# A change to a kernel

A Trainium2 kernel in Tile. Each change is traced through the code before it is run; then its result is given, and at the end why.

## The inputs

From the reference program:

~~~python
D_MODEL = 1024
BATCH = 1
SEQ = 1024
DEPTH = 1
DA_HEADS = 4
DA_HEAD_DIM = 64
DA_V_DIM = 2 * DA_HEAD_DIM
DA_QK_WIDTH = DA_HEADS * 2 * DA_HEAD_DIM
DA_WIDTH = DA_HEADS * DA_V_DIM
Q_BLOCK = 128
HB_HEADS = 4
HB_HEAD_DIM = 64
HB_WIDTH = HB_HEADS * HB_HEAD_DIM
MAX_NEG_LOGIT = 80.0
GC_HEADS = 4
GC_KEY_DIM = 32
GC_VAL_DIM = 64
GC_KEY_WIDTH = GC_HEADS * GC_KEY_DIM
GC_WIDTH = GC_HEADS * GC_VAL_DIM
GC_GATE_RANK = 16
GC_GATE_NORMALIZER = 16.0
CHUNK = 64
N_BRANCH = 3
D_FF = 4 * D_MODEL
N_MOD = 6
EPS = 1e-6
IN_SIZES = (DA_QK_WIDTH, DA_QK_WIDTH, DA_WIDTH,
            HB_WIDTH, HB_WIDTH, HB_WIDTH, HB_WIDTH, HB_WIDTH,
            GC_KEY_WIDTH, GC_KEY_WIDTH, GC_WIDTH, GC_WIDTH,
            GC_GATE_RANK, GC_GATE_RANK,
            N_BRANCH * D_MODEL)
D_IN = (2 * DA_QK_WIDTH + DA_WIDTH + 5 * HB_WIDTH + 2 * GC_KEY_WIDTH + 2 * GC_WIDTH
        + 2 * GC_GATE_RANK + N_BRANCH * D_MODEL)
DEPTH_2 = 2
HEAD_DIM = 64
ROPE_THETA = 500000.0
GRID_W = 64
def setup_inputs(seed=0):
    out = dict(first_inputs(seed))
    for name, value in second_inputs(seed + 1).items():
        if name != "x":
            out[name + "_2"] = value
    return out
def setup_inputs(seed=0):
    import zlib
    import numpy as np
    out = dict(_drawn_inputs(seed))
    spreads = {}
    factors = {'diff_subln_g': 4.325,
     'hgrn_norm_g': 4.165,
     'gla_gate_b': 4.848,
     'gla_norm_g': 4.706,
     'norm_mix_2': 2.85,
     'even_gmlp_norm_2': 4.384,
     'even_b_spatial_2': 4.292,
     'odd_cq_norm_2': 8.0,
     'odd_ckv_norm_2': 8.0,
     'odd_dq_norm_2': 8.0,
     'odd_dk_norm_2': 8.0,
     'final_norm_2': 2.837}
    for name, (base, spread) in spreads.items():
        noise = np.random.default_rng([zlib.crc32(name.encode()), seed]).standard_normal(out[name].shape)
        drawn = base * np.exp(spread * noise) if base else spread * noise
        out[name] = __import__('jax').numpy.asarray(drawn.astype(out[name].dtype))
    for name, factor in factors.items():
        out[name] = (out[name] * factor).astype(out[name].dtype)
    return out
~~~

## The kernel

This version passes the check below. Parts that the changes do not touch are left out, as marked.

~~~python
from contextlib import ExitStack, contextmanager
import concourse.bass as bass
import concourse.tile as tile
from concourse import mybir
F32 = mybir.dt.float32
FR = mybir.dt.float32r
BF = mybir.dt.bfloat16
I32 = mybir.dt.int32
U32 = mybir.dt.uint32
AF = mybir.ActivationFunctionType
ALU = mybir.AluOpType
AX = mybir.AxisListType
PSUM = bass.MemoryType.PSUM
DRAM = bass.MemoryType.DRAM
EPS = 1e-6
NT = 8
KD = 8
def dap(ap, offset, dims):
    return bass.AP(tensor=ap.tensor, offset=ap.offset + offset, ap=[list(d) for d in dims])
class Kern:
# ... lines 21 to 25 left out
    def setup(self, ctx):
        nc, tc, a = self.nc, self.tc, self.a
        self.const = ctx.enter_context(tc.tile_pool(name="const", bufs=1))
# ... lines 29 to 32 left out
        self.wp = ctx.enter_context(tc.tile_pool(name="wp", bufs=2))
        self.W = (self.wp, 2, 2)
        self.dram = ctx.enter_context(tc.tile_pool(name="dram", bufs=1, space=DRAM))
# ... lines 36 to 38 left out
        self.ident = c.tile([128, 128], F32, name="ident")
        nc.vector.tensor_scalar(self.ident, jp, 0.0, None, op0=ALU.is_equal)
# ... lines 41 to 44 left out
    def exp_ln_table(self):
        from concourse.act_sets import SETS
        i = [t.name for t in SETS].index("natural_log_exp_and_others")
        self.tc.keep_in_program_order(self.nc.scalar.add_instruction(mybir.InstLoadActFuncSet(
            name=self.nc.get_next_instruction_name(), act_func_set_id=i, ins=[], outs=[])))
    def mm(self, name="mm"):
        return self.psmm.tile([128, 2, 512], F32, name=name, tag="mm")
    def mb(self, name="mb"):
        if self.pss:
            return self.pss.tile([128, 512], F32, name=name, tag="s", bufs=3)
        return self.mm(name)[:, 0, :]
# ... lines 56 to 60 left out
    def tp(self, name="tp"):
        return self.pstp.tile([128, 4, 128], F32, name=name, tag="tp")
    def po(self, name="po"):
        return self.pso.tile([128, 512], F32, name=name, tag="po")
    def pj(self, name="pj"):
        return self.pspj.tile([128, 512], F32, name=name, tag="pj")
# ... lines 67 to 82 left out
        raw = pool.tile([128, 1024], F32, name="wraw", tag="wraw", bufs=nr)
# ... lines 84 to 88 left out
        hi = hl.tile([128, 1024], FR, name="whi", tag="whi", bufs=nh)
# ... lines 90 to 100 left out
    def w256(self, w, c0, W=None):
        r = []
        for g in range(2):
            r += self.parts(self.whalf(self.wsrc(w, 512 * g, 4, c0, 256), W=W), 256)
        return r
    def row(self, src, n, name, pool, bufs=None, off=0):
        kw = {} if bufs is None else {"bufs": bufs}
        t = pool.tile([128, n], F32, name=name, tag=name, **kw)
        self.nc.sync.dma_start(t, dap(src, off, [[0, 128], [1, n]]))
        return t
# ... lines 111 to 119 left out
    def rstd(self, ss, n, out):
        nc = self.nc
        v = self.const.tile(list(ss.shape), F32, name="rsv", tag="rsv%d" % ss.shape[1], bufs=2)
        s = self.const.tile(list(ss.shape), F32, name="rss", tag="rss%d" % ss.shape[1], bufs=2)
        nc.vector.tensor_scalar(v, ss, 1.0 / n, EPS, op0=ALU.mult, op1=ALU.add)
        nc.scalar.activation(s, v, AF.Ln)
        nc.scalar.activation(s, s, AF.Exp, scale=-0.5)
        nc.vector.scalar_tensor_tensor(v, v, -0.5, s, op0=ALU.mult, op1=ALU.mult)
        nc.vector.tensor_tensor(v, v, s, op=ALU.mult)
        nc.vector.scalar_tensor_tensor(out, v, 1.5, s, op0=ALU.add, op1=ALU.mult)
# ... lines 130 to 134 left out
        st = pool.tile([128, 2], F32, name="nst", tag="nst", bufs=4)
# ... lines 136 to 157 left out
        st = self.const.tile([128, 2 * n], F32, name="nst", tag="nst%d" % n, bufs=2)
# ... lines 159 to 165 left out
    def cols_T(self, xs, hT, t0, g, sh, pool, by_class=False):
# ... lines 167 to 205 left out
    def proj_T(self, wl, hT, out, h, k0=0):
        for k, w in enumerate(wl):
            self.mm3(out, w, [x[:, k0 + k, h * 512:(h + 1) * 512] for x in hT], k == 0, k == len(wl) - 1)
    def proj_T2(self, wl, hT, k0=0):
# ... lines 210 to 213 left out
    def proj_N(self, wl, hT, t, out, k0=0):
        for k, w in enumerate(wl):
            self.mm3(out, [x[:, k0 + k, t * 128:(t + 1) * 128] for x in hT], w, k == 0, k == len(wl) - 1)
    def proj_N2(self, wl, hT, evac, ps, k0=0):
        for t2 in range(4):
            p = ps()
            for u in range(2):
                self.proj_N(wl, hT, 2 * t2 + u, p[:, u * 256:(u + 1) * 256], k0)
            evac(t2, p.rearrange("p (u m) -> p u m", u=2))
# ... lines 223 to 254 left out
    def ada_sums(self, s, pool, tag, bufs, acc=None):
# ... lines 256 to 279 left out
    def q_stack(self, src, pb, dst, scale=1.0):
# ... lines 281 to 285 left out
    def k_stack(self, src, pb, kh, kl, both=True):
# ... lines 287 to 304 left out
    def p_transpose(self, e, pt, qi, sp=None):
# ... lines 306 to 318 left out
    def branch_a(self, hT, oa, first):
        nc, tc, a = self.nc, self.tc, self.a
        W = a["w_in"]
        with ExitStack() as ctx:
# ... lines 323 to 343 left out
            for hp in range(2):
# ... lines 345 to 347 left out
                for h in (2 * hp, 2 * hp + 1):
                    Q = [sp.tile([128, 1024], FR, name="daq%d" % i, tag="daq%d" % i) for i in range(2)]
# ... lines 350 to 360 left out
    def diff_head(self, sp, Q, KK, V, tab, nlam, ones, gcol, oa, h):
        nc = self.nc
        for qr in range(4):
# ... lines 364 to 368 left out
                st = sp.tile([128, 6], F32, name="dst", tag="dst", bufs=4)
# ... lines 370 to 392 left out
            sq = sp.tile([128, 256], F32, name="dsq", tag="dsq")
# ... lines 394 to 402 left out
        nc.scalar.activation(out, ss, AF.Ln, scale=1.0 / n, bias=self.eps)
# ... lines 404 to 421 left out
    def softplus_neg_abs(self, z, sp, bias=None):
# ... lines 423 to 439 left out
    def scan_group(self, sp, q, kf, kb, cf, cb, V, nh, escale, out):
# ... lines 441 to 482 left out
        for d, (k, cum, e) in enumerate(((kf, cf, 127), (kb, cb, 0))):
# ... lines 484 to 498 left out
            order = list(range(8)) if d == 0 else list(range(7, -1, -1))
# ... lines 500 to 529 left out
    def head_norm_gate(self, sp, p, gcol, gate, dst, row):
        nc = self.nc
        sq = sp.tile([128, 1024], F32, name="xq", tag="xq", bufs=2)
        rs = sp.tile([128, 1024], F32, name="xk", tag="xk", bufs=2)
        nc.scalar.activation(sq, p, AF.Square)
        for h in range(2):
            ps = self.po()
            nc.tensor.matmul(ps, self.bones, sq[:, h * 512:(h + 1) * 512], start=True, stop=True)
            self.rstd_wide(ps, 64, rs[:, h * 512:(h + 1) * 512])
        nc.vector.scalar_tensor_tensor(sq, p, gcol, rs, op0=ALU.mult, op1=ALU.mult)
        nc.gpsimd.tensor_tensor(sq, sq, gate, op=ALU.mult)
# ... lines 541 to 543 left out
    def branch_b(self, pD, vD, dst):
        nc, tc, a = self.nc, self.tc, self.a
        def load(t, k, i):
            r = 256 * k + 128 * i
            nc.sync.dma_start(t, pD[r:r + 128, :])
            return t
        with tc.tile_pool(name="hb", bufs=1) as sp:
# ... lines 551 to 557 left out
            V = sp.tile([128, 8, 256], F32, name="hv")
            self.load_V(vD, V)
            for i in range(2):
                q = sp.tile([128, 1024], F32, name="hq", tag="hq")
                sg = sp.tile([128, 1024], F32, name="hg", tag="hg")
# ... lines 563 to 586 left out
    def branch_c(self, pD, vD, dst, mid):
        nc, tc, a = self.nc, self.tc, self.a
        with tc.tile_pool(name="gc", bufs=1) as sp:
# ... lines 590 to 615 left out
            V = sp.tile([128, 8, 256], F32, name="gv")
            self.load_V(vD, V)
            sD = self.dram.tile([256, 1024], F32, name="sD")
            for j in range(2):
                sg = sp.tile([128, 1024], F32, name="gg", tag="gg")
# ... lines 621 to 626 left out
            def out(j, p):
                sg = sp.tile([128, 1024], F32, name="gg", tag="gg")
# ... lines 629 to 631 left out
    def load_T(self, src, T, rows=range(8)):
# ... lines 633 to 651 left out
    def store_cols(self, hT, dst, c0, sp, W, m=128):
        nc = self.nc
        wl = self.parts(self.whalf(self.wsrc(self.a["w_in"], 0, 8, c0, m), W=W), m, n=8)
# ... lines 655 to 660 left out
    def store_rows(self, hT, dst, c0, sp, W):
        nc = self.nc
        wl = self.w256(self.a["w_in"], c0, W)
        s = sp.tile([128, 1024], F32, name="gst", tag="gst", bufs=2)
        def evac(t2, p):
            if t2 == 2:
                s2.append(sp.tile([128, 1024], F32, name="gst", tag="gst", bufs=2))
# ... lines 668 to 676 left out
    def merge_ab(self, oT, gD, mD, sp, sf):
        nc = self.nc
        for j in range(8):
            wl = self.parts(self.whalf(self.up("w_up_a", 4, j), self.up("w_up_b", 2, j)), 128, n=6)
# ... lines 681 to 699 left out
    def merge_c(self, oT, gD, mD, mT, sp):
        nc = self.nc
        for j in range(8):
            wl = self.parts(self.whalf(self.up("w_up_c", 2, j)), 128, n=2)
# ... lines 704 to 712 left out
    def out_proj(self, T, w, xin, xout, gt, sp, fin, n, W):
        nc = self.nc
        X = []
        self.exp_ln_table()
        ws = [self.w256(w, 0, W)]
        for t2 in range(4):
# ... lines 719 to 739 left out
        st = sp.tile([128, 2 * n], F32, name="nst", tag="nst", bufs=4)
# ... lines 741 to 746 left out
    def mlp(self, hT, Y, sp, W2, gt, xin, last):
# ... lines 748 to 761 left out
        for b in range(16):
# ... lines 763 to 765 left out
            wl = [self.whalf(self.wsrc(w2, b * 256 + i * 128, 1, 0, 1024), W=W2) for i in range(2)]
# ... lines 767 to 790 left out
    def norm_mod(self, xin, gname, hT, sp, weights):
        nc, a = self.nc, self.a
        X = [[sp.tile([128, 1024], F32, name=n, tag=n, bufs=4) for n in ("xt", "xn")] for _ in range(NT)]
# ... lines 794 to 802 left out
        def row(x):
            p = self.mm()
            for h in range(2):
                nc.tensor.matmul(p[:, h, :], ones, x[:, h * 512:(h + 1) * 512], start=True, stop=True)
            return p.rearrange("p a b -> p (a b)")
        self.ada_sums(1, sp, "wad", 15, acc[1])
        nc.scalar.activation(sh, row(acc[2]), AF.Copy)
        nc.vector.scalar_tensor_tensor(G, row(acc[1]), 1.0, sh, op0=ALU.add, op1=ALU.mult)
# ... lines 811 to 833 left out
    def mlp_tail(self, Y, fg, x2, g2, h, sp):
        nc = self.nc
        T = []
# ... lines 837 to 859 left out
    def attn_head(self, sp, scores, V, dst, row, exp_scale, tab=None):
        nc = self.nc
        for qr in range(4):
            pt = self.pt_tiles(sp, 3 if tab is None else 2)
            rc = sp.tile([128, 2], F32, name="arc", tag="arc", bufs=2)
            for qi in range(2):
                t = qr * 2 + qi
                st = sp.tile([128, 2], F32, name="ast", tag="ast", bufs=4)
                p = self.mm("ps")
# ... lines 869 to 876 left out
                else:
                    nc.vector.tensor_reduce(out=st[:, 0:1], in_=pv, axis=AX.X, op=ALU.min)
# ... lines 879 to 884 left out
            for k in range(8):
                v = V(k)
# ... lines 887 to 889 left out
            for qi in range(2):
                nc.tensor.transpose(po[0:64, 256 + 128 * qi:384 + 128 * qi], rc[:, qi:qi + 1].to_broadcast([128, 64]),
                                    self.ident)
            t = sp.tile([64, 2, 256], F32, name="fo", tag="fo", bufs=1)
            nc.scalar.activation(t[:, 0, :], po[64:128, :256], AF.Copy)
            nc.scalar.activation(t[:, 1, :], po[0:64, 256:512], AF.Copy)
# ... lines 896 to 898 left out
            nc.sync.dma_start(dst[row:row + 64, qr * 256:(qr + 1) * 256], t)
    def rope_N(self, sp, x1, x2, cos, sin, pool=False, free=None):
        eng = self.nc.gpsimd if pool else self.nc.vector
        s = list(x1.shape)
# ... lines 903 to 914 left out
    def pair_stacks(self, x, kind, T, scale=1.0, ps=None, by_class=False, gs=range(2)):
        nc = self.nc
        for g in gs:
            p = (ps or self.tp)()
            for t in range(4):
                nc.tensor.transpose(p[:, t, :], x(4 * g + t), self.ident)
            pv = p.rearrange("p a b -> p (a b)")
            sl = slice(g * 512, (g + 1) * 512)
            for i in range(2):
                if kind == "q":
                    self.q_stack(pv[64 * i:64 * i + 64], 64 * i, T[i][:, sl], scale)
                else:
                    src, kk = pv[64 * i:64 * i + 64], [y[:, sl] for y in T[i]]
                    if by_class:
                        src = src.rearrange("p (t c j) -> p c t j", t=4, c=4)
                        kk = [y.rearrange("p (c g t j) -> p g c t j", c=4, g=2, t=4)[:, g] for y in T[i]]
                    self.k_stack(src, 64 * i, *kk, not by_class)
    def band_table(self, tab, sp):
        nc = self.nc
        for g in range(2):
            o = tab[:, 960 * g:960 * g + 960]
            ab, c = [sp.tile([128, 960], F32, name="bt%d" % i, tag="Q", bufs=3) for i in range(2)]
            di, m = [sp.tile([128, 960], I32, name="bi%d" % i, tag="K%d" % i, bufs=3) for i in range(2)]
            nc.gpsimd.iota(di, pattern=[[-1, 960]], base=896 - 960 * g, channel_multiplier=1)
            nc.vector.tensor_copy(ab, di)
            nc.vector.scalar_tensor_tensor(ab, ab, -1.0, ab, op0=ALU.mult, op1=ALU.max)
            nc.vector.tensor_scalar(m, di, 15, None, op0=ALU.bitwise_and)
            nc.vector.tensor_scalar(c, m, 0.0, None, op0=ALU.is_equal)
            nc.vector.tensor_scalar(m, di, 3, None, op0=ALU.bitwise_and)
            nc.vector.tensor_scalar(o, m, 0.0, None, op0=ALU.is_equal)
            nc.vector.scalar_tensor_tensor(o, ab, 256.0, o, op0=ALU.is_le, op1=ALU.mult)
            nc.vector.tensor_tensor(c, c, o, op=ALU.add)
            nc.vector.scalar_tensor_tensor(c, ab, 64.0, c, op0=ALU.is_le, op1=ALU.add)
            nc.vector.tensor_scalar(o, c, 0.0, 1.0e30, op0=ALU.is_equal, op1=ALU.mult)
            nc.vector.tensor_scalar(ab, c, 2.0, -0.6931471805599453, op0=ALU.is_equal, op1=ALU.mult)
# ... lines 950 to 1010 stand in the diff
        for i in range(2):
            t = s1.tile([128, NT, 8], F32, name="ecs%d" % i)
            for c in range(4):
                nc.sync.dma_start(t[32 * c:32 * c + 32], dap(a["rope_even"], i * 8192 + 8 * c,
                                                             [[32, 32], [1024, NT], [1, 8]]))
            cs.append(t[:, :, None, :].to_broadcast([128, NT, 4, 8]))
        def values(h):
            vc = s2.tile([128, 8, 128], FR, name="vc", tag="vc", bufs=2)
            va = s2.tile([128, 9, 128], FR, name="va", tag="va", bufs=2)
            o, D = h % 4 * 128, vD[h // 4]
            nc.sync.dma_start(vc.bitcast(F32), dap(D, o, [[512, 128], [128 * 512, 8], [1, 128]]))
            for c in range(4):
                d = va[32 * c:32 * c + 32].bitcast(F32)
                nc.sync.dma_start(d[:, 1:8, :], dap(D, o + (c * 256 + 16) * 512, [[512, 32], [32 * 512, 7], [1, 128]]))
                nc.sync.dma_start(d[:, 0:9:8, :], dap(D, o + c * 256 * 512, [[512, 32], [224 * 512, 2], [1, 128]]))
            return vc, va
        made = []
        rests = [[s1.tile([128, 1024], FR, name="kl%d%d" % (i, j)) for j in range(2)] for i in range(2)]
        for r in rests:
            for j in range(2):
                nc.gpsimd.memset(r[j][64 - 64 * j:128 - 64 * j].bitcast(F32), 0.0)
        ps = lambda: self.pj().rearrange("p (a b) -> p a b", a=4)
        def stacks(pair):
            Q, K, kl, x, wl, p = [], [], [], [], [], []
            made.append((Q, K, kl))
            def project(j):
                i, u = divmod(j, 2)
                if j == 0:
                    for g in range(2):
                        hq = self.whalf(*[self.wsrc(w, 512 * g + 128 * k, 1, 128 * pair + c, 128)
                                          for k in range(4) for c in (0, 768)])
                        wl.extend(self.parts(hq, 256))
                if j % 4 == 0:
                    x.append(s1.tile([128, 4, 2, 128], F32, name="eqk", tag="eqk", bufs=2))
                if u == 0:
                    p.append(self.pj())
                self.proj_N(wl, hT, 2 * i + u, p[0][:, u * 256:(u + 1) * 256])
# ... lines 1048 to 1050 left out
                nc.scalar.activation(y.rearrange("p t a b -> p (t a b)"), p.pop(), AF.Copy)
                if i % 2:
                    y = x[-1].rearrange("p t a (h c) -> p t (a h) c", h=2)
                    self.rope_N(s1, y[:, :, :, 0:8], y[:, :, :, 8:16], *[z[:, 2 * i - 2:2 * i + 2] for z in cs], pool=True)
            def queries(g):
                if not g:
                    Q.extend(s1.tile([128, 1024], FR, name="Q%d" % i, tag="Q", bufs=3) for i in range(2))
                self.pair_stacks(lambda t: x[g][:, t % 4, 0, :], "q", Q, -0.125, ps, True, [g])
            def keys(g):
                if not g:
                    K.extend(s1.tile([128, 1024], FR, name="K%d" % i, tag="K", bufs=3) for i in range(2))
                    kl.extend(rests[pair % 2])
                self.pair_stacks(lambda t: x[g][:, t % 4, 1, :], "k", list(zip(K, kl)), 1.0, ps, True, [g])
            return [lambda f=f, i=i: f(i) for f, n in ((project, 8), (queries, 2), (keys, 2)) for i in range(n)]
        vD = [self.dram.tile([1024, 512], F32, name="vD%d" % i) for i in range(3)]
        def v_steps(q):
            wl, ps = [], []
            def part(j):
                i, u = divmod(j, 2)
                if j == 0:
                    wl.extend(self.w256(w, 1536 + 256 * q, None if q else W2))
                if u == 0:
                    ps.append(self.mb())
                self.proj_N(wl, hT, 2 * i + u, ps[0][:, u * 256:(u + 1) * 256])
                if u == 0:
                    return
                p = ps.pop()
                v = s1.tile([128, 2, 4, 128], FR, name="vs", tag="vs")
                self.split_into(p.rearrange("p (u h d) -> p u h d", u=2, h=4), v[:, :, :, 0:64], v[:, :, :, 64:128])
                for c in range(4):
# ... lines 1081 to 1099 stand in the diff
        step(-1)
        s2 = between()
        tab = s2.tile([128, 1152], F32, name="tab")
        nc.sync.dma_start(tab, a["even_bands"])
        place = s2.tile([128, 4, 128], F32, name="place")
        nc.sync.dma_start(place, a["even_place"])
        part = s2.tile([128, NT], F32, name="part")
        nc.sync.dma_start(part, a["even_part"])
        te = nc.tensor
        def near(p, t, q, KK):
            st, sd = (0, 16) if t == 0 else (208, 16) if t == 7 else (32 * t - 16, 32)
# ... lines 1111 to 1123 left out
        def turned(e, order):
            p = self.tp("pt")
            for y, (t, k) in enumerate(order):
                te.transpose(p[:, y, :], e[:, t, 128 * k:128 * k + 128], self.ident)
            return p
        def parts():
            return [s2.tile([128, 4, 128], FR, name="P%d" % i, tag="P%d" % i, bufs=3) for i in range(2)]
        def fold(po, o, b):
            x, y = [p.rearrange("p (x y j) -> p x y j", j=32, x=o.shape[1]) for p in (po[0:64, :], po[64:128, :])]
            if b:
                x, y = y, x
            nc.scalar.activation(o, y, AF.Copy)
            nc.vector.tensor_tensor(o, x, o, op=ALU.add)
        def attn(h, Q, K, kl, before):
            KK = (K, kl)
# ... lines 1139 to 1141 left out
            sA, sB = [s2.tile([128, 2, 8], F32, name=n, tag="st", bufs=4) for n in ("sA", "sB")]
            Qc = s2.tile([128, 1024], FR, name="Qc", tag="Qc")
            nc.gpsimd.tensor_scalar(Qc.rearrange("p (c t j) -> p t c j", c=4, t=NT),
                                    Q.bitcast(F32).rearrange("p (t c j) -> p t c j", c=4, t=NT), 1.0, 0.0,
                                    op0=ALU.mult, op1=ALU.add)
            def weights(scores, q, t, st):
                e = s2.tile([128, 2, 256], F32, name="e", tag="e", bufs=4)
                p = self.mb("ps").rearrange("p (a b) -> p a b", a=2)
# ... lines 1150 to 1157 left out
            for u in range(2):
                po = bank(u)
                for m in range(2):
                    t = 4 * u + 2 * m
                    P = parts()
                    self.split_into(turned(weights(near, Q, t, sA), ((0, 0), (0, 1), (1, 0), (1, 1))), *P)
# ... lines 1164 to 1171 left out
            for u in range(2):
                po = bank(u)
                for c in range(2):
                    P = parts()
# ... lines 1176 to 1183 left out
            def factors():
                p = self.tp("px")
# ... lines 1186 to 1207 left out
            def join(u):
                r = f[0]
                if not u:
                    f.append(s2.tile([64, 8, 128], F32, name="oO", tag="oO"))
# ... lines 1212 to 1229 left out
        for h in range(12):
            if h == 11:
                last()
            Q, K, kl = made[h // 2]
# ... lines 1234 to 1240 left out
        wr = self.const.tile([128, 8, 16], F32, name="wr", tag="wr")
        nc.sync.dma_start(wr, dap(a["moe_w_router_2"], i * 16384, [[16, 128], [2048, 8], [1, 16]]))
        nc.vector.tensor_tensor(wr, wr, gc[:, :, None].to_broadcast([128, 8, 16]), op=ALU.mult)
        st = sp.tile([128, NT, 4], F32, name="nst")
# ... lines 1245 to 1274 left out
        for nm, shape, d in (("same_expert", [2, 128], BF), ("bit_pairs", [15, 4], I32), ("one_to_128", [128], BF),
                             ("token", [3 * NT], BF)):
# ... lines 1277 to 1287 left out
        at = ta("at", [128])
# ... lines 1289 to 1323 left out
        slot = ta("slot", [NT, 16], BF)
        nc.vector.tensor_copy(slot, p[:, 0, :].rearrange("p (t e) -> p t e", t=NT))
        return slot
    def moe(self, i, xD, hD, lg, sp, sr, cs, W, finish):
# ... lines 1328 to 1337 left out
        slot = self.top_c(lg, sr, cs)
# ... lines 1339 to 1350 left out
            xg = self.wp.tile([128, 1024], F32, name="wraw", tag="wraw", bufs=2)
# ... lines 1352 to 1357 left out
            x = pool.tile([128, 1024], F32, name="wraw", tag="wraw", bufs=bufs)
# ... lines 1359 to 1362 left out
            hi, lo = [W[2].tile([128, 1024], FR, name=y, tag=y, bufs=W[4]) for y in ("whi", "wlo")]
# ... lines 1364 to 1373 left out
        def up(e, xT, p, j):
            nm = ("moe_w_gate_2", "moe_w_up_2")[j]
            for kg in range(4):
                wl = weights(nm, (i * 16 + e) * 4 + kg)
# ... lines 1378 to 1404 left out
        def tile():
            return W[0].tile([128, 1024], F32, name="wraw", tag="wraw", bufs=W[1])
        def add(e):
            off, gate, _ = r[e]
            y = self.wp.tile([128, 1024], FR, name="whi", tag="whi", bufs=2).bitcast(F32)
# ... lines 1410 to 1442 left out
    def rms_N(self, sp, x, n, g, sq=None):
        nc = self.nc
        a = x.shape[1]
        if sq is None:
            sq = sp.tile([128, a * n], F32, name="rsq", tag="qn")
        sq = sq.rearrange("p (a n) -> p a n", a=a)
        ss = sp.tile([128, a], F32, name="rnss", tag="rnss%d" % a)
        rs = sp.tile([128, a], F32, name="rnrs", tag="rnrs%d" % a)
        nc.gpsimd.tensor_tensor(sq, x, x, op=ALU.mult)
# ... lines 1452 to 1462 left out
    def rope_tab(self, sp, name, half, nh, free=None):
# ... lines 1464 to 1481 left out
    def odd_c(self, cc, dst, sc, sp, meanwhile):
# ... lines 1483 to 1492 left out
        KT = [[sp.tile([128, 1024], FR, name="ck%d%d" % (i, j), tag="K", bufs=4) for j in range(2)] for i in range(2)]
# ... lines 1494 to 1506 left out
        def stacks(qn, wk, h):
            K = KT[h % 2]
            Q = [sp.tile([128, 1024], FR, name="cq%d" % j, tag="Q", bufs=4) for j in range(2)]
# ... lines 1510 to 1525 left out
        def attn(QK, V, h):
            Q, K = QK
# ... lines 1528 to 1533 left out
        for hg in range(2):
# ... lines 1535 to 1546 left out
            V = sc.tile([128, NT, 4, 128], FR, name="cv", tag="cv")
# ... lines 1548 to 1575 left out
    def odd_d(self, dd, V, dst, sp):
        KK = [[sp.tile([128, 1024], FR, name="K%d%d" % (i, j), tag="K", bufs=4) for j in range(2)] for i in range(2)]
        self.pair_stacks(lambda t: dd[:, t, 512:640], "k", KK)
        def stacks(hp):
            Q = [sp.tile([128, 1024], FR, name="Q%d" % i, tag="Q", bufs=4) for i in range(2)]
# ... lines 1581 to 1586 left out
        Q = stacks(0)
        for hp in range(4):
# ... lines 1589 to 1591 left out
            Q = nxt
# ... lines 1593 to 1595 left out
    def dtile(self, name, rows=1024):
        return self.dram.tile([rows, 1024], F32, name=name)
    def hT(self, pool, name):
        return [pool.tile([128, 8, 1024], FR, name=name + str(i)) for i in range(2)]
    def program(self, ctx):
        nc, tc, a = self.nc, self.tc, self.a
        self.setup(ctx)
        for n, r, c in (("w_in", 1024, 6688), ("ada_w", 1024, 6144), ("w_up_a", 512, 1024), ("w_up_b", 256, 1024),
                        ("w_up_c", 256, 1024), ("mlp_w1", 1024, 4096), ("mlp_w2", 4096, 1024), ("w_out", 1024, 1024),
                        ("even_w_in_2", 1024, 2816), ("even_w_out_2", 1024, 1024), ("odd_w_in_2", 1024, 1184),
# ... lines 1606 to 1608 left out
        P = {}
        def opn(name, side="left"):
            p = tc.tile_pool(name=name, bufs=1, side=side)
            P[name] = p
            return p.__enter__()
        def cls(*names):
            for n in names:
                P.pop(n).__exit__(None, None, None)
        def banks(single):
            if self.psmm or self.pss:
                cls("ps")
            P["ps"] = p = tc.tile_pool(name="ps", bufs=2, space=PSUM)
            p = p.__enter__()
            self.psmm, self.pss = (None, p) if single else (p, None)
        oD, x1, x2, x3, h4, x5, h6, eD, cD = [self.dtile(n) for n in (
            "oD", "x1", "x2", "x3", "h4", "x5", "h6", "eD", "cD")]
        gD, mD = self.dtile("gD", 3072), self.dtile("mD")
        banks(False)
        h = self.hT(opn("h1", "right"), "h1")
        first = self.norm_mod(a["x"], "norm_mix_g", h, opn("n1", "right"), lambda: self.w256(a["w_in"], 1024))
        cls("n1")
        sf = opn("fl")
        W = (sf, 1, 2)
        pB, pC = self.dtile("pB"), self.dtile("pC", 544)
        vB, vC = [self.dram.tile([1024, 256], F32, name=n) for n in ("vB", "vC")]
# ... lines 1634 to 1645 left out
        sp = opn("ad")
# ... lines 1647 to 1649 left out
        cls("ad")
        oT = []
        def mid():
            for j in range(24):
                self.store_cols(h, gD[j * 128:(j + 1) * 128, :], 3616 + j * 128, sf, W)
            cls("h1")
            oT.append([opn("ot%d" % i, "right").tile([128, 6, 1024], FR, name="oT%d" % i) for i in range(2)])
            self.load_T(oD, oT[0], range(6))
            self.merge_ab(oT[0], gD, mD, opn("ox", "right"), sf)
        self.branch_c(pC, vC, oD, mid)
        cls("fl")
        mT = self.hT(opn("mt"), "mT")
        sp = opn("op")
        o = [sp.tile([128, 2, 1024], FR, name="oC%d" % i) for i in range(2)]
        self.load_T(oD[768:1024, :], o, range(2))
        self.merge_c(o, gD, mD, mT, sp)
        cls("op", "ox", "ot1", "ot0")
        ww = opn("ww", "right")
        sp = opn("wo")
# ... lines 1669 to 1672 left out
        def fin(t0, xs):
            if not H:
                cls("ww")
                H.extend(self.hT(opn("h2", "right"), "h2"))
# ... lines 1677 to 1679 left out
        cls("wo", "mt")
        Y = opn("my").tile([128, NT, 1024], F32, name="Y")
        sp = opn("ml")
        gt, fg = [sp.tile([128, 1024], F32, name=n) for n in ("gt", "fg")]
        self.colrow(self.mod[:, 40:48], gt, 8)
        nc.sync.dma_start(fg, dap(a["final_norm_g"], 0, [[0, 128], [1, 1024]]))
        H = []
        def last():
            cls("h2")
            H.extend(self.hT(opn("he", "right"), "he"))
            return self.mlp_tail(Y, fg, x2, self.col("norm_mix_2", 0, 8), H, sp)
        self.mlp(h, Y, sp, (opn("mw"), 1, 4), gt, x1, last)
        h = H
        cls("mw")
        cls("ml", "my")
# ... lines 1695 to 1708 stand in the diff
            hl = opn("eT", "right")
            T.extend((self.w_rows("even_w_out_2", hl), "eT"))
        self.even_attn(h, a["even_w_in_2"], eD, s1, W2, between, last)
        cls("eb", "ea")
        self.out_moe(0, *T, eD, 5, x2, x3, h4, opn, cls, banks, None, "left")
        dd = opn("dd", "right").tile([128, NT, 768], F32, name="dd")
        V = opn("dv", "right").tile([128, NT, 2, 128], FR, name="dvv")
        cc = opn("cc").tile([128, NT, 416], F32, name="cc")
        h = self.hT(opn("ho", "right"), "ho")
        sp = opn("n3", "right")
        self.norm_T(x3, self.row(a["norm_mix_2"], 1024, "ng", sp, off=1024), h, sp)
        cls("n3")
        sd = opn("dp", "right")
        proj = self.odd_proj(h, a["odd_w_in_2"], cc, dd, (self.wp, 2, 2, opn("pw", "right")))
        next(proj)
        self.odd_c_in(cc, sd)
        for _ in proj:
            pass
        cls("pw", "dp", "ho")
        sp = opn("oc", "right")
        self.odd_c(cc, cD, opn("oy"), sp, lambda: self.odd_d_in(dd, V, sp, cc.rearrange("p t c -> p (t c)")))
        cls("oy", "cc")
        hl = opn("ow")
        wl = self.w_rows("odd_w_out_2", hl)
        self.odd_d(dd, V, cD, sp)
        cls("oc", "dv", "dd")
        def finish(share, add, rows, r, tile):
            out, g = a["out"], tile()
            nc.sync.dma_start(g, dap(a["final_norm_2"], 0, [[0, 128], [1, 1024]]))
            X = [tile() for _ in range(NT)]
            for t, x in enumerate(X):
                nc.sync.dma_start(x, x5[t * 128:(t + 1) * 128, :])
            for t in range(0, NT, 4):
                if t:
                    yield
                xn = [tile() for _ in range(4)]
                self.norm_tiles(X[t:t + 4], g, xn)
# ... lines 1746 to 1755 left out
        self.out_moe(1, wl, "ow", cD, 7, x3, x5, h6, opn, cls, banks, finish, "right")
        cls("ps")
# ... lines 1758 to 1761 left out
    def out_moe(self, i, wl, hl, src, late, xin, xD, hD, opn, cls, banks, finish, side):
        nc = self.nc
        mx = opn("mx", side)
        sr = opn("mr", side)
        lg = sr.tile([128, NT, 16], F32, name="lg")
        cs = self.route_consts(sr)
        sp = opn("eo", side)
        half, whole = self.moe_in(i, sp, hD, lg)
        ks = [k for k in range(8) if k != late] + [late]
        for t in range(NT):
            T = [self.wp.tile([128, 1024], FR, name=n, tag=n, bufs=2).rearrange("p (k j) -> p k j", k=8)
                 for n in ("whi", "wlo")]
            lo = T[1].bitcast(F32)
            cuts = [(0, late), (late + 1, 8), (late, late + 1)]
            for k0, k1 in cuts:
                if k1 > k0:
                    nc.sync.dma_start(lo[:, k0:k1, :], dap(src, k0 * 128 * 1024 + t * 128,
                                                           [[1024, 128], [128 * 1024, k1 - k0], [1, 128]]))
            for k0, k1 in cuts if t < 2 else [(0, 8)]:
                if k1 > k0:
                    self.split_into(lo[:, k0:k1, :], *[y[:, k0:k1, :] for y in T], leng="dve" if t % 2 else "pool")
            if t % 3 < 2:
                x = self.wp.tile([128, 1024], F32, name="wraw", tag="wraw", bufs=2)
# ... lines 1785 to 1788 left out
            pr = self.pj() if t % 2 else self.po()
            for h in range(2):
                for k in ks:
                    self.mm3(p[h], [y[:, k, :] for y in T], wl[k][h], k == ks[0], k == late)
# ... lines 1793 to 1797 left out
            for _ in range(2 if t < 7 else 0):
                nc.gpsimd.tensor_copy(mx.tile([128, 1024], F32, name="wraw", tag="wraw", bufs=18)[:, 0:1], x[:, 0:1])
        cls("eo")
        if self.pss:
            banks(False)
        cls(hl)
        mw = opn("mw", "left" if side == "right" else "right")
        self.moe(i, xD, hD, lg, opn("mo", side), sr, cs, (mx, 18, mw, 8, 4), finish)
        cls("mo", "mr", "mx", "mw")
def rope_tables(theta, half, pos):
    import numpy as np
    inv = np.power(np.float32(theta), -np.arange(half, dtype=np.float32) * np.float32(1.0 / half))
    ang = pos.astype(np.float32)[:, None] * inv[None, :].astype(np.float32)
    return np.stack([np.cos(ang), np.sin(ang)]).astype(np.float32)
def even_bands():
    import numpy as np
    p = np.arange(128)
    p = 4 * (p % 32) + p // 32
    r = []
    for t, starts in ((0, (0, 16)), (1, (16, 48)), (7, (208, 224))):
        n = [t, t + 1]
        k = np.stack([np.arange(s, s + 32) for s in starts])
        new = np.stack([(k[b] >= 32 * n[b] - 16) & (k[b] < 32 * n[b] + 16) for b in range(2)])[None, :, None]
        k = 4 * k[:, None] + np.arange(4)[None, :, None]
        d = np.abs((128 * t + p)[:, None, None, None] - k[None])
        r.append(np.where((d <= 64) & new, np.float32(0), np.float32(1e30)).reshape(128, 256))
    d = np.arange(128)[:, None] + 128 - np.arange(384)[None]
    n = (np.abs(d) <= 64).astype(np.float32) + (d % 4 == 0)
    r.append(np.where(n > 0, -np.log(np.maximum(n, 1)), 1e30))
    return np.concatenate(r, 1).astype(np.float32)
def even_places():
    import numpy as np
    p, c, q = np.arange(128)[:, None, None], np.arange(4)[None, :, None], np.arange(128)[None, None, :]
    return ((p == 32 * c + q % 32).astype(np.float32).reshape(128, 512),
            (np.arange(128)[:, None] // 32 == np.arange(8)[None] % 4).astype(np.float32))
_INS = ["x", "c", "ada_w", "ada_b", "norm_mix_g", "norm_mlp_g", "w_in", "diff_lambda", "diff_subln_g",
        "hgrn_lb_logits", "hgrn_norm_g", "gla_gate_w2", "gla_gate_b", "gla_norm_g", "w_up_a", "w_up_b", "w_up_c",
        "w_out", "mlp_w1", "mlp_w2", "final_norm_g", "norm_mix_2", "norm_ffn_2", "even_w_in_2", "even_gmlp_norm_2",
        "even_w_spatial_2", "even_b_spatial_2", "even_w_out_2", "odd_w_in_2", "odd_cq_norm_2", "odd_w_cq_up_2",
        "odd_ckv_norm_2", "odd_w_ckv_up_2", "odd_dq_norm_2", "odd_dk_norm_2", "odd_w_out_2", "moe_w_router_2",
        "moe_w_gate_2", "moe_w_up_2", "moe_w_down_2", "final_norm_2"]
def kernel(**inputs):
    import numpy as np
# ... lines 1841 to 1844 left out
    pos = np.arange(1024)
    data = {n: np.ascontiguousarray(inputs[n]) for n in _INS}
    for n in ("moe_w_gate_2", "moe_w_up_2"):
        w = np.asarray(inputs[n]).reshape(2 * 16 * 4, 2, 128, 512)
        data[n] = np.ascontiguousarray(w.transpose(0, 2, 1, 3))
    data["rope_even"] = rope_tables(500000.0, 8, pos)
    data["rope_odd"] = rope_tables(500000.0, 16, pos)
    data["rope_row"] = rope_tables(10000.0, 16, pos // 64)
    data["rope_col"] = rope_tables(10000.0, 16, pos % 64)
    p = np.arange(128)
    same = p[:, None] % 16 == p[None, :] % 16
    data["same_expert"] = np.stack([same, same & (p[:, None] < p[None, :] - 15)], 1).astype(bf16)
    data["bit_pairs"] = np.tile(np.array([[j << (28 - 2 * r) for j in range(4)] for r in range(15)], np.int32),
                                (128, 1, 1))
    data["even_bands"] = even_bands()
    data["even_place"], data["even_part"] = even_places()
# ... lines 1861 to 1866 stand in the diff
        a[n] = nc.dram_tensor("in_%s_dram" % n, v.shape, mybir.dt.from_np(v.dtype), kind="ExternalInput").ap()
    a["out"] = nc.dram_tensor("out_0_dram", (1, 1024, 1024), F32, kind="ExternalOutput").ap()
    with tile.TileContext(nc, schedule_with_timeline_sim=True) as tc:
        with ExitStack() as ctx:
            Kern(nc, tc, a).program(ctx)
    r = run_bass_kernel_spmd(nc, [arrays], core_ids=[0])
    return r.results[0]["out_0_dram"]
~~~

## The check

Each version is built for the chip and then run in the instruction-level simulator with its race detector on. The run must end, and the outputs must be finite and agree with the reference within bounds. A version can fail by a data race, a semaphore race, a deadlock, NaN or inf, wrong values, a read of memory that it has not written, or a refusal by the build. The simulator fills memory that was never written with NaN and refuses most reads of bytes that still belong to an earlier tile. Tile gives a tile its slot at its first write; tiles of one tag take their slots in the order in which the code first writes them, while other ready work may be reordered; a deadlock over slots is found when the kernel is built.

## Change 1, to the kernel above

~~~diff
--- before.py
+++ after.py
@@ -950,61 +950,6 @@
             nc.vector.tensor_tensor(o, o, ab, op=ALU.add)
             nc.vector.tensor_scalar(ab, c, 3.0, -1.0986122886681098, op0=ALU.is_equal, op1=ALU.mult)
             nc.vector.tensor_tensor(o, o, ab, op=ALU.add)
-    def even_gmlp(self, hT, w, dst, sp, W2):
-        nc, a = self.nc, self.a
-        zz = []
-        for i in range(2):
-            z = sp.tile([128, NT, 256], F32, name="z%d" % i)
-            self.proj_N2(self.w256(w, 2304 + 256 * i, W2 if i else None), hT, lambda t2, p: nc.scalar.activation(
-                z[:, 2 * t2:2 * t2 + 2, :], p, AF.Gelu_apprx_tanh), self.mb)
-            zz.append(z)
-        yield
-        self.exp_ln_table()
-        u, vv = zz
-        grow = self.row(a["even_gmlp_norm_2"], 256, "zg", sp)
-        sq = sp.tile([128, NT, 256], F32, name="zsq")
-        ss = sp.tile([128, 32], F32, name="zss")
-        rs = sp.tile([128, 32], F32, name="zrs")
-        nc.gpsimd.tensor_tensor(sq, vv, vv, op=ALU.mult)
-        v32 = lambda x: x.rearrange("p t (g c) -> p (t g) c", g=4)
-        nc.vector.tensor_reduce(out=ss, in_=v32(sq), axis=AX.X, op=ALU.add)
-        self.rstd(ss, 64, rs)
-        nc.vector.tensor_tensor(v32(vv), v32(vv), rs[:, :, None].to_broadcast([128, 32, 64]), op=ALU.mult)
-        nc.gpsimd.tensor_tensor(vv, vv, grow[:, None, :].to_broadcast([128, NT, 256]), op=ALU.mult)
-        ws = sp.tile([128, 4, 128], F32, name="zws")
-        for c in range(4):
-            nc.sync.dma_start(ws[32 * c:32 * c + 32], dap(a["even_w_spatial_2"], 128 * c,
-                                                          [[512, 32], [128 * 128, 4], [1, 128]]))
-        br = sp.tile([4, 128], F32, name="zbr")
-        nc.sync.dma_start(br, a["even_b_spatial_2"][0])
-        ws, br = self.by_class(ws, sp, "zwc"), self.by_class(br[:, None, :], sp, "zbq")[:, 0, :]
-        p = self.tp("pws")
-        for g in range(4):
-            nc.tensor.transpose(p[:, g, :], ws[:, g, :], self.ident)
-        wt = sp.tile([128, 4, 128], F32, name="zwt")
-        nc.vector.tensor_copy(wt, p)
-        p = self.tp("pbs")
-        nc.tensor.transpose(p[:, 0, 0:4], br, self.ident[0:4, 0:4])
-        bc = sp.tile([128, 4], F32, name="zbc")
-        nc.vector.tensor_copy(bc, p[:, 0, 0:4])
-        for g in range(4):
-            p = self.mb("pm").rearrange("p (t c) -> p t c", t=NT)
-            gs = slice(g * 64, (g + 1) * 64)
-            nc.tensor.matmul(p, wt[:, g, :], vv[:, :, gs], start=True, stop=True)
-            nc.vector.scalar_tensor_tensor(sq[:, :, gs], p, bc[:, g:g + 1], u[:, :, gs], op0=ALU.add, op1=ALU.mult)
-        for i in range(2):
-            o = sp.tile([128, 1024], F32, name="zo", tag="zo", bufs=1)
-            for g in range(2):
-                p = self.tp("pzt")
-                for t in range(4):
-                    nc.tensor.transpose(p[:, t, :], sq[:, 4 * g + t, i * 128:(i + 1) * 128], self.ident)
-                nc.scalar.activation(o[:, g * 512:(g + 1) * 512].rearrange("p (t j c) -> p t c j", t=4, c=4),
-                                     p.rearrange("p t (c j) -> p t c j", c=4), AF.Copy)
-            nc.sync.dma_start(dst[768 + i * 128:768 + (i + 1) * 128, :], o)
-    def by_class(self, x, sp, name):
-        y = sp.tile(list(x.shape), F32, name=name)
-        self.nc.vector.tensor_copy(y.rearrange("p a (c j) -> p a c j", c=4), x.rearrange("p a (j c) -> p a c j", c=4))
-        return y
     def even_attn(self, hT, w, dst, s1, W2, between, last):
         nc, a = self.nc, self.a
         cs = []
@@ -1081,19 +1026,91 @@
                     nc.sync.dma_start(dap(vD[q], (c * 256 + 64 * i) * 512, [[512, 32], [32 * 512, 2], [1, 512]]),
                                       v[32 * c:32 * c + 32].bitcast(F32).rearrange("p u h d -> p u (h d)"))
             return [lambda i=i: part(i) for i in range(8)]
+        zD = self.dram.tile([1024, 512], F32, name="zD")
+        def z_steps(q):
+            wl, ps = [], []
+            def part(j):
+                i, u = divmod(j, 2)
+                if j == 0:
+                    wl.extend(self.w256(w, 2304 + 256 * q))
+                if u == 0:
+                    ps.append(self.pj())
+                self.proj_N(wl, hT, 2 * i + u, ps[0][:, u * 256:(u + 1) * 256])
+                if u == 0:
+                    return
+                z = s1.tile([128, 1024], FR, name="zs", tag="vs").bitcast(F32)[:, 0:512]
+                nc.scalar.activation(z, ps.pop(), AF.Copy)
+                nc.sync.dma_start(dap(zD, 256 * i * 512 + 256 * q, [[512, 128], [128 * 512, 2], [1, 256]]),
+                                  z.rearrange("p (u m) -> p u m", u=2))
+            return [lambda i=i: part(i) for i in range(8)]
+        def gated():
+            r = []
+            f, o = [x.bitcast(F32) for x in rests[0]]
+            wt, grow, bc = f[:, 0:512].rearrange("p (g t) -> p g t", g=4), f[:, 512:768], f[:, 768:772]
+            st = s1.tile([128, 2, 2, 16], F32, name="zst")
+            def load():
+                nc.sync.dma_start(wt, a["even_w_spatial_2"])
+                nc.sync.dma_start(bc, a["even_b_spatial_2"])
+                nc.sync.dma_start(grow, dap(a["even_gmlp_norm_2"], 0, [[0, 128], [1, 256]]))
+                V = [s1.tile([128, 4, 2, 128], F32, name="zv", tag="eqk", bufs=2).rearrange("p t a b -> p t (a b)")
+                     for _ in range(2)]
+                U = [s1.tile([128, 1024], FR, name="zu", tag=n, bufs=3).bitcast(F32).rearrange("p (t m) -> p t m", t=4)
+                     for n in ("Q", "K")]
+                r.extend((U, V))
+                for q, x in ((1, V), (0, U)):
+                    for g in range(2):
+                        nc.sync.dma_start(x[g], dap(zD, 512 * g * 512 + 256 * q, [[512, 128], [128 * 512, 4], [1, 256]]))
+                for x in V + U:
+                    nc.scalar.activation(x, x, AF.Gelu_apprx_tanh)
+                self.exp_ln_table()
+            def norm(g):
+                v = r[1][g]
+                sq = o.rearrange("p (t m) -> p t m", t=4)
+                h4 = lambda x: x.rearrange("p t (h c) -> p (t h) c", h=4)
+                ss, rs = st[:, g, 0], st[:, g, 1]
+                nc.gpsimd.tensor_tensor(sq, v, v, op=ALU.mult)
+                nc.vector.tensor_reduce(out=ss, in_=h4(sq), axis=AX.X, op=ALU.add)
+                self.rstd(ss, 64, rs)
+                nc.vector.tensor_tensor(h4(v), h4(v), rs[:, :, None].to_broadcast([128, 16, 64]), op=ALU.mult)
+                nc.gpsimd.tensor_tensor(v, v, grow[:, None, :].to_broadcast([128, 4, 256]), op=ALU.mult)
+            def mix(k):
+                U, V = r
+                p = self.pj().rearrange("p (t c) -> p t c", t=NT)
+                gs = slice(k * 64, (k + 1) * 64)
+                for g in range(2):
+                    nc.tensor.matmul(p[:, 4 * g:4 * g + 4], wt[:, k, :], V[g][:, :, gs], start=True, stop=True)
+                for g in range(2):
+                    nc.vector.scalar_tensor_tensor(U[g][:, :, gs], p[:, 4 * g:4 * g + 4], bc[:, k:k + 1], U[g][:, :, gs],
+                                                   op0=ALU.add, op1=ALU.mult)
+            def turn(i):
+                for g in range(2):
+                    p = self.pj().rearrange("p (t j) -> p t j", t=4)
+                    for t in range(4):
+                        nc.tensor.transpose(p[:, t, :], r[0][g][:, t, i * 128:(i + 1) * 128], self.ident)
+                    nc.scalar.activation(o[:, g * 512:(g + 1) * 512].rearrange("p (t j c) -> p t c j", t=4, c=4),
+                                         p.rearrange("p t (c j) -> p t c j", c=4), AF.Copy)
+                nc.sync.dma_start(dst[768 + i * 128:768 + (i + 1) * 128, :], o)
+            steps = lambda f, n: [lambda i=i: f(i) for i in range(n)]
+            return [load] + steps(norm, 2) + steps(mix, 4) + steps(turn, 2)
         order = {}
         P, V = [stacks(pair) for pair in range(6)], [v_steps(q) for q in range(3)]
         p, v = P[0], V[0]
         order[-1] = p[0:6] + p[8:9] + p[6:8] + p[10:11] + v[0:2] + p[9:10] + v[2:4] + p[11:12] + v[4:8]
         def plan(unit, n, *steps):
             for i, f in enumerate(steps):
-                order.setdefault(max(unit + n * i, 0), []).append(f)
+                order.setdefault(max(unit + int(n * i), 0), []).append(f)
         for i in range(1, 6):
             p = P[i]
-            plan(16 * i - 20, 1, *p[0:8])
+            plan(16 * i - 20, 1.5, *p[0:8])
             plan(16 * i - 8, 1, p[8], p[10], p[9], p[11])
-        plan(4, 1, *V[1])
-        plan(36, 1, *V[2])
+        plan(6, 3, *V[1])
+        plan(34, 3, *V[2])
+        plan(67, 1.25, *z_steps(1), *z_steps(0))
+        z = gated()
+        plan(87, 1, *z[0:1])
+        plan(89, 1, *z[1:3])
+        plan(90, 1, *z[3:7])
+        plan(93, 1, *z[7:9])
         def step(unit):
             for f in order.get(unit, ()):
                 f()
@@ -1695,14 +1712,9 @@
         banks(True)
         s1 = opn("ea")
         W2 = (opn("ew"), 2, 2)
-        sg = opn("eg")
-        gmlp = self.even_gmlp(h, a["even_w_in_2"], eD, sg, W2)
-        next(gmlp)
         T = []
         def between():
-            for _ in gmlp:
-                pass
-            cls("eg", "ew")
+            cls("ew")
             return opn("eb")
         def last():
             cls("he")
@@ -1861,6 +1873,10 @@
     data["one_to_128"] = np.tile(p + 1, (128, 1)).astype(bf16)
     data["token"] = np.concatenate([np.tile(p[:, None], (1, NT)), np.tile(128 * p[:NT], (128, 1)),
                                     np.zeros((128, NT))], 1).astype(bf16)
+    q = 4 * (p % 32) + p // 32
+    w = np.asarray(inputs["even_w_spatial_2"]).reshape(4, 128, 128)
+    data["even_w_spatial_2"] = np.ascontiguousarray(w[:, q][:, :, q].transpose(2, 0, 1))
+    data["even_b_spatial_2"] = np.ascontiguousarray(np.asarray(inputs["even_b_spatial_2"]).reshape(4, 128)[:, q].T)
     arrays, a = {}, {}
     for n, v in data.items():
         arrays["in_%s_dram" % n] = v
~~~

### Trace

1. Hunks in order.
   - Hunk 1 deletes `even_gmlp` and `by_class`, with their `z*` tiles and their `mb`/`tp` banks.
   - Hunk 2 adds the DRAM tile `zD`, `z_steps` (default weight slots, PSUM tag `pj`, SBUF tag `vs`) and `gated` (reuses `rests[0]`, `eqk`, `Q`, `K`, `pj`).
   - Hunk 2 also re-paces `plan`: `int(n * i)`, pair projections every 1.5 units, V steps every 3, z steps every 1.25 from unit 67, gate steps from unit 87.
   - Hunk 3 drops pool `eg` and the generator; `between` closes only `ew`.
   - Hunk 4 permutes and transposes `even_w_spatial_2` and `even_b_spatial_2` on the host.

2. Removal. `even_gmlp` wrote `dst[768:1024]`; `turn` now does. `by_class` was called only inside the deleted function among the printed lines. `sg` and `gmlp` have no printed reader left. The removed waits were all Tile's own, so none is owed by hand.

3. Host layout. `w[:, q][:, :, q].transpose(2, 0, 1)` is [128 in, 4, 128 out], which fits `wt` [128, 4, 128] as stationary operand. The bias becomes [128, 4] and fits `f[:, 768:772]`. With q = 4*(p % 32) + p//32, rows are in class order, as the old `by_class` view gave (c outer, j inner). The output view `(t j c) -> p t c j` undoes it as before. Values look right.

4. Does `gated` overwrite live rows of `rests[0]`? `kl.extend(rests[pair % 2])` gives it to pairs 0, 2 and 4. Eight units per head put pair 4 at units 64 to 79. The load comes at 87, and pair 5 reads `rests[1]`, so readers of the old contents come earlier in code and Tile orders the overwrite after them. `f` uses 512 + 256 + 4 = 772 of 1024 columns; `o` is fully written by `sq` or the copies before it is read.

5. `eqk` has two slots and pair 5's two `x` tiles are last read by queries and keys at 72 to 75; `zv` takes them at 87. For `Q` and `K`, pair 5 holds two of three slots, and the third was pair 4's. These close on the tile releases. The two `start=True` matmuls in `mix` write disjoint columns of one bank. The Trainium skill states that the second clears only written-bits, not data, and nothing accumulates afterwards, so both halves stand.

6. Weight slots. `self.W = (self.wp, 2, 2)` and `hi = hl.tile([128, 1024], FR, name="whi", tag="whi", bufs=nh)`: two `whi` slots by default. One pair's `project(0)` calls `whalf` twice (g = 0, 1), and `w256` also calls it twice. So each set of projection weights takes both slots and keeps them until its step j=7, because `proj_N` walks all eight entries of `wl` every time. The body of `whalf` is partly left out; the printed tuple and tag give the count. Which units now overlap?

7. Pair 1: start -4, offsets int(1.5 j) = 0,1,3,4,6,7,9,10, so units 0,0,0,0,2,3,5,6. `V[1]` starts at 6, planned after the pair, so project(7) comes first. No overlap there.

8. `V[1]` runs at 6,9,...,27 while pair 2 projects at 12,13,15,16,18,19,21,22. Pair 2's weights must wait for `V[1]` step 7 at 27. Could that close a cycle? V parts write `self.mb()`, tag `s`, and `vs`; neither waits on pair 2, since heads up to unit 27 use pairs 0 and 1. Pair 2's `pj` tiles are used by nobody else in that span. It stalls but can finish before head 4 at unit 32.

9. `V[2]` at 34,37,...,55 against pair 3 at 28,29,31,32,34,35,37,38. `V[2]` step 0 waits for pair 3's project(7). Its tag `s` tile holds up later score tiles, but project 5 to 7 do not need tag `s`, so they can go ahead. No cycle. Pair 4 (44 to 54) then waits on `V[2]` step 7, which needs tags `s` and `vs` and earlier heads, not `pj`.

10. `z_steps(1)` from 67 at 1.25: units 67,68,69,70,72,73,74,75. Pair 5 starts at 60: 60,61,63,64,66,67,69,70. Unit 66 is j=4, with a fresh `pj`; 67 is j=5; 69 is j=6, with `if u == 0: p.append(self.pj())`; 70 is j=7. The first z part lies at 67, between pair 5's j=5 and j=6. It executes `wl.extend(self.w256(w, 2304 + 256 * q))` and `ps.append(self.pj())`, then `proj_N` into that tile.

11. Question: can the z part at 67 get its weights? Both `whi` slots belong to pair 5's `wl` until the matmuls of project(7). Those write the `pj` tile that project(6) first writes. Unlike V's parts, the z part also writes tag `pj`, and its tile comes in code order before project(6)'s tile.

12. The chain is:
    - the z `pj` tile's first write is a matmul that reads the z weights;
    - the z weights' first `whi` write needs a slot released by pair 5's project(7);
    - project(7) writes the `pj` tile first written by project(6);
    - that tile has the same tag and is first written only after the z `pj` tile.

    This is a cycle. Does the number of `pj` buffers (left out) break it? No: first writes of one tag keep code order whatever the free slots. Does reordering of ready work break it? Project(6) is not ready under that order. In step 9 the same overlap was saved because V used tag `s`.

13. Could z's weights come from another pool? `w256` is called without `W`, and the calls in `stacks` pass none either, so both take the same default. `W2` is already closed in `between`.

14. Remaining places. `zs` with tag `vs` has the byte size of `vs`, 1024 four-byte elements. `zD` columns 256*q and rows 256*i cover [1024, 512]. `rstd` on [128, 16] makes two small new tags. ScalarE on FR tiles bitcast to F32 writes SBUF. None of these is met before the cycle.

15. Weighing: the only fault found is the slot cycle between `whi` and `pj` at units 67 to 70, and it holds on every schedule. It should be found while the kernel is being built, so a deadlock is forecast. The residual doubt is the unseen part of `whalf`.

Verdict before the run: it deadlocks (chance of passing: 14 in 100).

### Result

The version deadlocked.

~~~text
DeadlockException: Deadlock detected!
Tile wr_31977 (needed by I-31978, InstDMACopy from kernel.py::1259) is waiting for a slot of tag 'wr' (without tag= or offset=, a tile's tag is its name) of pool 'const' (bufs=1); all of that tag's slots are held by wr_20118.
Tile wraw_19072 (needed by I-19073, InstDMACopy from kernel.py::87) is waiting for a slot of tag 'wraw' (without tag= or offset=, a tile's tag is its name) of pool 'wp' (bufs=2); all of that tag's slots are held by wraw_18431, wraw_18437.
Tile whi_18433 (needed by I-18435, InstActivation from kernel.py::74) is waiting for a slot of tag 'whi' (without tag= or offset=, a tile's tag is its name) of pool 'wp' (bufs=2); all of that tag's slots are held by whi_18010, whi_18023.
If the tiles on a line above must be live at the same time, raise bufs= for their tag or give some of them another tag.
  line 1885, in kernel: with tile.TileContext(nc, schedule_with_timeline_sim=True) as tc:
~~~

## Why change 1 failed

Another version passed the same check. Against the failing version (the hunks that bear on the fault; 6 others are left out):

~~~diff
--- before.py
+++ after.py
@@ -1034,7 +1034,7 @@
                 if j == 0:
                     wl.extend(self.w256(w, 2304 + 256 * q))
                 if u == 0:
-                    ps.append(self.pj())
+                    ps.append(self.mb())
                 self.proj_N(wl, hT, 2 * i + u, ps[0][:, u * 256:(u + 1) * 256])
                 if u == 0:
                     return
~~~

The message shows two `whi` holders, `whi_18010` and `whi_18023`, one waiter `whi_18433`, both `wraw` slots filled by the same later load, and a third load (`wraw_19072`) behind it. The `wr` line is downstream. The message does not name the units; likely they are pair 5 and the two `z_steps`, since those start at units 60, 67 and 77.

Pair 5's `project` parts fall at 60, 61, 63, 64, 66, 67, 69, 70. The first z part falls at 67, before `project(6)` at 69. It calls `self.w256(w, 2304 + 256 * q)`, which needs `whi` slots that pair 5 keeps until `project(7)`. It also calls `ps.append(self.pj())`, so its `pj` tile must be first written before the one from `project(6)`. The z matmul waits for weights, the weights wait for `project(7)`, and that waits behind the z `pj` tile.

The deciding rule is the stated one of Tile: tiles of one tag are first written in code order. Buffer counts do not loosen it.

The repair's `ps.append(self.mb())` takes z out of tag `pj`. Pair 5 can then finish and free `whi`, which cures the cycle.

On a chip. The build stops while the instructions are being ordered, so no program exists and nothing reaches a chip.

The trace in hindsight. The forecast was right. Steps 11 and 12 decided it: the `whi`-to-`pj` chain between pair 5 and the z part at unit 67. The unit lists recount correctly: 60, 61, 63, 64, 66, 67, 69, 70 and 67, 68, 69, 70, 72, 73, 74, 75. 

Steps 6 and 13 rested on left-out lines, namely the body of `whalf` and its default `W`. The message settles both: `whi` and `wraw` sit in pool `wp` with bufs=2. Step 9's contrast, that V is safe because it writes tag `s`, is borne out by the passing version, which moves z to the same tag through `mb`. Step 8's remark on who uses `pj` leaned on attention lines left out.

To carry over. When steps are re-paced so that two interleaved units share a weight tag whose slots one unit fills, check whether the later unit also first-writes a tile of another shared tag before the earlier unit's last tile of that tag.
